# A change to a kernel

A Trainium2 kernel in Tile for eight cores. Each change is traced through the code before it is run; then its result is given, and at the end why.

## The inputs

From the reference program:

~~~python
D_MODEL = 1024
BATCH = 1
SEQ = 1024
DEPTH = 1
ATTN_W = D_MODEL // 2
N_ATTN_HEADS = 8
HEAD_DIM = ATTN_W // N_ATTN_HEADS
POOL_W = D_MODEL - ATTN_W
POOL_WINDOWS = (2, 4, 8, 16)
POOL_C = POOL_W // len(POOL_WINDOWS)
IN_COLS = 3 * ATTN_W + N_ATTN_HEADS + POOL_W
D_FF = 2816
CONV_W = 3
Q_BLOCK = 128
EPS = 1e-6
kernel_name = "hybrid_fox_pool_convffn_adaln"
_drawn_inputs = setup_float32
def setup_float32(seed: int = 0) -> dict:
    key = jax.random.key(0)
    ks = jax.random.split(key, 18)
    f32 = jnp.float32
    nrm = lambda k, shape, s: jax.random.normal(k, shape, f32) * s
    return {
        "x": nrm(ks[0], (BATCH, SEQ, D_MODEL), 1.0),
        "c": nrm(ks[1], (BATCH, D_MODEL), 1.0),
        "mod_w": nrm(ks[2], (DEPTH, D_MODEL, 6 * D_MODEL), 0.5 * D_MODEL ** -0.5),
        "mod_b": nrm(ks[3], (DEPTH, 6 * D_MODEL), 0.02),
        "norm1_g": 1.0 + nrm(ks[4], (DEPTH, D_MODEL), 0.02),
        "norm2_g": 1.0 + nrm(ks[5], (DEPTH, D_MODEL), 0.02),
        "w_in": nrm(ks[6], (DEPTH, D_MODEL, IN_COLS), D_MODEL ** -0.5),
        "b_f": jax.random.uniform(ks[7], (DEPTH, N_ATTN_HEADS), f32, 1.0, 6.0),
        "pool_w": nrm(ks[8], (DEPTH, len(POOL_WINDOWS), POOL_C, POOL_C), POOL_C ** -0.5),
        "pool_scale": 1.0 + nrm(ks[9], (DEPTH, POOL_W), 0.1),
        "w_out": nrm(ks[10], (DEPTH, ATTN_W + POOL_W, D_MODEL), (ATTN_W + POOL_W) ** -0.5),
        "ffn_up": nrm(ks[11], (DEPTH, D_MODEL, 2 * D_FF), D_MODEL ** -0.5),
        "ffn_conv_w": nrm(ks[12], (DEPTH, CONV_W, 2 * D_FF), CONV_W ** -0.5),
        "ffn_conv_b": nrm(ks[13], (DEPTH, 2 * D_FF), 0.02),
        "ffn_down": nrm(ks[14], (DEPTH, D_FF, D_MODEL), D_FF ** -0.5),
        "final_g": 1.0 + nrm(ks[15], (D_MODEL,), 0.02),
    }
def setup_float32(seed=0):
    import zlib
    import numpy as np
    out = dict(_drawn_inputs(seed))
    spreads = {}
    factors = {'norm1_g': 8.0, 'norm2_g': 8.0, 'pool_scale': 3.004, 'ffn_conv_b': 8.0, 'final_g': 2.855}
    for name, (base, spread) in spreads.items():
        noise = np.random.default_rng([zlib.crc32(name.encode()), seed]).standard_normal(out[name].shape)
        drawn = base * np.exp(spread * noise) if base else spread * noise
        out[name] = __import__('jax').numpy.asarray(drawn.astype(out[name].dtype))
    for name, factor in factors.items():
        out[name] = (out[name] * factor).astype(out[name].dtype)
    return out
def setup_inputs():
    return {k: jnp.asarray(v).astype(jnp.bfloat16) for k, v in setup_float32(0).items()}
~~~

## The kernel

This version passes the check below.

~~~python
import numpy as np
import ml_dtypes
from concourse import mybir
import concourse.bass as bass
BF = mybir.dt.bfloat16
F32 = mybir.dt.float32
A = mybir.AluOpType
AF = mybir.ActivationFunctionType
AX = mybir.AxisListType
G8 = [list(range(8))]
ALL = ("core_a", "core_b", "hbm")
NEG = -1.0e30
EPS = 1e-6
FT = ((0, 128), (128, 128), (256, 96))
def input_shard_spec():
    return {
        "w_out": (None, None, "core_a"),
        "ffn_down": (None, None, "core_a"),
        "final_g": ("core_a",),
    }
def _tables():
    k = np.arange(128)
    eye = np.eye(128, dtype=np.float32)
    sb = np.zeros((128, 384), np.float32)
    sb[:, 0:128] = eye
    sb[:, 128:256] = np.where(k[None, :] > k[:, None], NEG, 0.0)
    sb[:, 256:384] = np.where(k[:, None] > k[None, :], NEG, 0.0)
    sf = np.zeros((128, 384), np.float32)
    sf[:, 0:128] = eye
    sf[:, 128:256] = (k[:, None] <= k[None, :])
    sf[:, 256:384] = 1.0
    pb = np.zeros((8, 128, 272), np.float32)
    pf = np.zeros((8, 128, 10), np.float32)
    for r in range(8):
        w = (2, 4, 8, 16)[r // 2]
        d = k[None, :] - k[:, None]
        inside = (d >= 0) & (d < w)
        pb[r, :, 0:128] = inside / float(w) - eye
        pb[r, :, 128:256] = inside / np.minimum(k + 1, w)[None, :] - eye
        d2 = (k[None, :16] + 128) - k[:, None]
        pb[r, :, 256:272] = (d2 < w) / float(w)
        pf[r, :, 0] = 1.0 - r // 4
        pf[r, :, 1] = r // 4
        pf[r, :, 2 + r % 4] = 1.0
        pf[r, :, 6 + r % 4] = 1.0
    return sb.astype(ml_dtypes.bfloat16), sf, pb.astype(ml_dtypes.bfloat16), pf
def kernel(tc, ins, outs):
    nc = tc.nc
    ET = mybir.EngineType
    with tc.manual_schedule(engines={ET.PE, ET.Activation, ET.DVE, ET.SP}):
        _body(tc, ins, outs)
def _body(tc, ins, outs):
    nc = tc.nc
    out = outs[0][0]
    n_sb, n_sf, n_pb, n_pf = _tables()
    t_sb = nc.inline_tensor(n_sb)
    t_sf = nc.inline_tensor(n_sf)
    t_pb = nc.inline_tensor(n_pb)
    t_pf = nc.inline_tensor(n_pf)
    SYNC = mybir.DependencyInfo(mybir.DependencyClass.Sync, mybir.DependencyReason.DATA)
    def after(later, earlier):
        tc.add_manual_dep(later.ins, earlier.ins.name, SYNC, reason="load order")
    x = ins["x"][0]
    mod_w = ins["mod_w"][0].rearrange("(k p) f -> p k f", p=128)
    w_in = ins["w_in"][0].rearrange("(k p) f -> p k f", p=128)
    w_out = ins["w_out"][0]
    up = ins["ffn_up"][0].rearrange("(k p) f -> p k f", p=128)
    dma = nc.sync.dma_start
    V, S, P, TE = nc.vector, nc.scalar, nc.gpsimd, nc.tensor
    from contextlib import ExitStack
    with ExitStack() as st:
        sb = st.enter_context(tc.sbuf_pool(name="sb", bufs=1))
        wk = st.enter_context(tc.sbuf_pool(name="wk", bufs=2))
        ps = st.enter_context(tc.psum_pool(name="ps", bufs=1))
        def mm_bank(shape=(128, 512), dtype=F32):
            return ps.tile(list(shape), dtype, name="mm", tag="mm", bufs=6)
        def T(name, shape, dtype=BF, tag=None):
            return sb.tile(list(shape), dtype, name=name, tag=tag or name)
        xn = T("xn", [128, 8, 1024], tag="b16a")
        xv = x.rearrange("(t p) f -> p t f", p=128)
        vec = T("vec", [29, 128])
        mbv = T("mbv", [2, 128])
        cst = T("cst", [128, 384])
        S.dma_start(out=vec[0:8, :], in_=ins["c"][:, :].rearrange("a (k p) -> (a k) p", p=128))
        S.dma_start(out=xn[:, 0, :], in_=xv[:, 0, :])
        S.preload_act_table_set("natural_log_exp_and_others")
        dma(out=cst[:], in_=t_sb[:, :])
        pid = nc.sync.partition_id()
        mw1 = T("mw1", [128, 8, 256], tag="s4")
        for a in range(2):
            dma(out=mw1[:, 4 * a:4 * a + 4, :], in_=mod_w[:, 4 * a:4 * a + 4, bass.ds(pid * 256, 256)])
        mb = ins["mod_b"][0:1, :]
        dma(out=mbv[:], in_=mb[:, bass.ds(pid * 256, 256)].rearrange("a (k p) -> (a k) p", p=128))
        for t in range(1, 4):
            dma(out=xn[:, t, :], in_=xv[:, t, :])
        dma(out=vec[24:28, :], in_=mb[:, bass.ds(pid * 512 + 2048, 512)].rearrange("a (k p) -> (a k) p", p=128))
        dma(out=vec[8:16, :], in_=ins["norm1_g"][0:1, :].rearrange("a (k p) -> (a k) p", p=128))
        dma(out=vec[16:24, :], in_=ins["norm2_g"][0:1, :].rearrange("a (k p) -> (a k) p", p=128))
        for a in range(2):
            dma(out=vec[28:29, 64 * a:64 * a + 64], in_=ins["pool_scale"][0:1, bass.ds(pid * 64, 64)])
        win = T("win", [128, 8, 257])
        pwt = T("pwt", [128, 64])
        wug = T("wug", [128, 8, 128], tag="s2a")
        bf_b = T("bf_b", [128, 1])
        gate0 = dma(out=win[:, :, 0:64], in_=w_in[:, :, bass.ds(pid * 64, 64)])
        dma(out=win[:, :, 64:128], in_=w_in[:, :, bass.ds(pid * 64 + 512, 64)])
        dma(out=wug[:], in_=w_in[:, :, bass.ds((pid // 2) * 128 + 1544, 128)])
        dma(out=pwt[:], in_=ins["pool_w"][0][bass.ds(pid // 2, 1), :, bass.ds((pid % 2) * 64, 64)].rearrange("a c d -> (a c) d"))
        dma(out=win[:, :, 128:192], in_=w_in[:, :, bass.ds(pid * 64 + 1024, 64)])
        dma(out=win[:, :, 256:257], in_=w_in[:, :, bass.ds(pid + 1536, 1)])
        dma(out=bf_b[:], in_=ins["b_f"][0:1, bass.ds(pid, 1)].to_broadcast([128, 1]))
        cfs = T("cfs", [128, 384], F32)
        dma(out=cfs[:], in_=t_sf[:, :])
        for t in range(4, 8):
            dma(out=xn[:, t, :], in_=xv[:, t, :])
        cpb = T("cpb", [128, 272])
        dma(out=cpb[:], in_=t_pb[bass.ds(pid, 1), :, :].rearrange("a p f -> (a p) f"))
        cpf = T("cpf", [128, 10], F32)
        dma(out=cpf[:], in_=t_pf[bass.ds(pid, 1), :, :].rearrange("a p f -> (a p) f"))
        mw2 = T("mw2", [128, 8, 512], tag="b8")
        for a in range(2):
            dma(out=mw2[:, 4 * a:4 * a + 4, :], in_=mod_w[:, 4 * a:4 * a + 4, bass.ds(pid * 512 + 2048, 512)])
        wc = T("wc", [128, 8, 512])
        dma(out=wc[0:64, :, :], in_=w_out[0:512, :].rearrange("(r p) f -> p r f", p=64))
        dma(out=wc[64:128, :, :], in_=w_out[512:1024, :].rearrange("(r p) f -> p r f", p=64))
        xo = T("xo", [128, 2, 512])
        rbp = pid % 4
        chp = pid // 4
        for h in range(2):
            dma(out=xo[:, h, :], in_=x[bass.ds(rbp * 128 + h * 512, 128), bass.ds(chp * 512, 512)])
        cwn = T("cwn", [8, 352])
        for gv in range(2):
            dma(out=cwn[3 * gv:3 * gv + 3, :], in_=ins["ffn_conv_w"][0][:, bass.ds(pid * 352 + gv * 2816, 352)])
            dma(out=cwn[6 + gv:7 + gv, :], in_=ins["ffn_conv_b"][0:1, bass.ds(pid * 352 + gv * 2816, 352)])
        wup = T("wup", [128, 8, 704])
        for a in range(4):
            for gv in range(2):
                dma(out=wup[:, 2 * a:2 * a + 2, gv * 352:(gv + 1) * 352],
                    in_=up[:, 2 * a:2 * a + 2, bass.ds(pid * 352 + gv * 2816, 352)])
        fgb = T("fgb", [128, 512])
        gate1 = dma(out=fgb[:], in_=ins["final_g"][:].unsqueeze(0).to_broadcast([128, 512]))
        wd = T("wd", [128, 3, 8, 512])
        dv = ins["ffn_down"][0].rearrange("(r c) f -> c r f", c=352)
        for i, (o, m) in enumerate(FT):
            for a in range(4):
                dma(out=wd[0:m, i, 2 * a:2 * a + 2, :], in_=dv[o:o + m, 2 * a:2 * a + 2, :])
        ident, maskS, maskT = cst[:, 0:128], cst[:, 128:256], cst[:, 256:384]
        identf, tri, onesf = cfs[:, 0:128], cfs[:, 128:256], cfs[:, 256:384]
        bandm, band0, bandh = cpb[:, 0:128], cpb[:, 128:256], cpb[:, 256:272]
        sel0, sel1, pmask = cpf[:, 0:1], cpf[:, 1:2], cpf[:, 2:10]
        mixg = [T(f"mixg{h}", [128, 8, 128]) for h in range(2)]
        m2g = T("m2g", [128, 8, 4], F32)
        x1g = [T(f"x1g{h}", [128, 8, 512]) for h in range(2)]
        sqg = [T(f"sqg{h}", [128, 8], F32) for h in range(2)]
        fg = [[T(f"fg{h}{i}", [128, 8, 128]) for i in range(3)] for h in range(2)]
        fsg = [T(f"fsg{h}", [128, 8], F32) for h in range(2)]
        m1g = T("m1g", [128, 8, 2], F32)
        dsts = [m1g, m2g, *mixg, *x1g, *sqg, *fg[0], *fg[1], *fsg]
        block = tc.collective(replica_groups=G8, shared_outs=[d[:] for d in dsts], sems=16)
        cc = block.__enter__()
        s_m1, s_m2, s_mix0, s_mix1, s_x0, s_x1, s_q0, s_q1, s_y0, s_y1, *s_f = cc.sems
        late = {}
        ones_b = T("ones_b", [128, 1])
        P.memset(ones_b[:], 1.0)
        nhalf = T("nhalf", [128, 4], F32)
        P.memset(nhalf[:], -0.5)
        qa = T("qa", [128, 1024])
        ka = T("ka", [128, 1024])
        va = T("va", [128, 8, 130])
        P.memset(qa[64:128, :], 0.0)
        P.memset(ka[64:128, :], 0.0)
        P.memset(qa[64:67, :], 1.0)
        P.memset(ka[96:98, :], 1.0)
        P.memset(va[:, :, 64:65], 1.0)
        def gather(dst, src, sem, pattern="R p f -> S p R f"):
            inc = cc.remote_dma_broadcast_einops(dst, src, remote_sem=sem, repeat=pattern)
            cc.wait_inc(sem, inc, acquire=[dst])
        def a2a(dst, src, sem):
            inc = cc.remote_dma_broadcast_einops(dst, src, remote_sem=sem, rearrange="R p S f -> S p R f")
            cc.wait_inc(sem, inc, acquire=[dst])
        def mean_eps(dst, ssq):
            V.tensor_scalar(out=dst, in0=ssq, scalar1=1.0 / 1024.0, scalar2=EPS, op0=A.mult, op1=A.add)
        ctp = mm_bank([128, 8], BF)
        TE.transpose(ctp[:], vec[0:8, :], ident[0:8, 0:8])
        cs = T("cs", [128, 8], F32)
        V.tensor_copy(out=cs[:], in_=ctp[:])
        ce = T("ce", [128, 8], F32)
        S.activation(out=ce[:], in_=cs[:], func=AF.Exp, scale=-1.0)
        V.tensor_scalar(out=ce[:], in0=ce[:], scalar1=1.0, scalar2=None, op0=A.add)
        V.reciprocal(out=ce[:], in_=ce[:])
        V.tensor_tensor(out=cs[:], in0=cs[:], in1=ce[:], op=A.mult)
        cact = T("cact", [128, 8, 2])
        V.tensor_copy(out=cact[:, :, 0], in_=cs[:])
        V.tensor_tensor(out=cact[:, :, 1], in0=cs[:], in1=cact[:, :, 0], op=A.subtract)
        def matvec(name, w, n, bias):
            p = mm_bank([128, n, 2])
            for i in range(n):
                for k in range(8):
                    TE.matmul(p[:, i, :], w[:, k, i * 128:(i + 1) * 128], cact[:, k, :], start=(k == 0), stop=(k == 7))
            m = T(name, [128, n], F32)
            V.tensor_tensor(out=m[:], in0=p[:, :, 0], in1=bias, op=A.add)
            return m, V.tensor_tensor(out=m[:], in0=m[:], in1=p[:, :, 1], op=A.add)
        vecT = T("vecT", [128, 29], F32)
        xT = T("xT", [128, 8, 1024], tag="b16b")
        ssx = T("ssx", [128, 8], F32)
        rsx = T("rsx", [128, 8], F32)
        rhl = T("rhl", [128, 8, 2])
        rsb = T("rsb", [128, 1024], F32)
        def x_transpose(t):
            tp = mm_bank([128, 1024], BF)
            for k in range(8):
                TE.transpose(tp[:, k * 128:(k + 1) * 128], xn[:, t, k * 128:(k + 1) * 128], ident)
            dst = xT[:, :, t * 128:(t + 1) * 128]
            src = tp[:].rearrange("p (k f) -> p k f", k=8)
            if t % 2:
                V.tensor_copy(out=dst, in_=src)
            else:
                S.copy(out=dst, in_=src)
        def x_gram(t):
            gp = mm_bank([128, 128])
            for k in range(8):
                v = xT[:, k, t * 128:(t + 1) * 128]
                TE.matmul(gp[:], v, v, start=(k == 0), stop=(k == 7))
            junk = wk.tile([128, 128], BF, name="junk")
            V.scalar_tensor_tensor(out=junk[:], in0=gp[:], scalar=1.0, in1=ident, op0=A.mult, op1=A.mult, accum_out=ssx[:, t:t + 1])
        def x_rstd(h):
            b = slice(4 * h, 4 * h + 4)
            mean_eps(rsx[:, b], ssx[:, b])
            S.activation(out=rsx[:, b], in_=rsx[:, b], func=AF.Ln)
            S.activation(out=rsx[:, b], in_=rsx[:, b], func=AF.Exp, scale=-0.5)
            V.tensor_copy(out=rhl[:, b, 0], in_=rsx[:, b])
            V.tensor_tensor(out=rhl[:, b, 1], in0=rsx[:, b], in1=rhl[:, b, 0], op=A.subtract)
        def x_rbc(h):
            rp = mm_bank()
            for j in range(4):
                for c in range(2):
                    TE.matmul(rp[:, j * 128:(j + 1) * 128], rhl[:, 4 * h + j, c:c + 1].to_broadcast([128, 128]), ident, start=(c == 0), stop=(c == 1))
            S.copy(out=rsb[:, h * 512:(h + 1) * 512], in_=rp[:])
        wuT = T("wuT", [128, 8, 128], tag="s2b")
        def pool_weights():
            tp = mm_bank([128, 1024], BF)
            for k in range(8):
                TE.transpose(tp[:, k * 128:(k + 1) * 128], wug[:, k, :], ident)
            S.copy(out=wuT[:].rearrange("p k f -> p (k f)"), in_=tp[:])
            up_ = mm_bank([128, 8, 64])
            for k in range(8):
                TE.matmul(up_[:, k, :], wuT[:, k, :], pwt[:], start=True, stop=True)
            V.tensor_copy(out=win[:, :, 192:256], in_=up_[:])
        a1 = T("a1", [128, 8], F32)
        sh1 = T("sh1", [128, 8])
        bqk = T("bqk", [128, 1], F32)
        bq8 = T("bq8", [64, 1], F32)
        bvu = T("bvu", [128, 129], F32)
        def scale_qk():
            bqp = mm_bank([128, 1])
            for k in range(8):
                TE.matmul(bqp[:], win[:, k, 0:128], sh1[:, k:k + 1], start=(k == 0), stop=(k == 7))
            V.tensor_copy(out=bqk[:], in_=bqp[:])
            V.tensor_scalar(out=bq8[:], in0=bqk[0:64, :], scalar1=0.125, scalar2=None, op0=A.mult)
            for k in range(8):
                if k % 2:
                    S.mul(out=win[:, k, 0:128], in_=win[:, k, 0:128], mul=a1[:, k:k + 1])
                else:
                    V.tensor_scalar(out=win[:, k, 0:128], in0=win[:, k, 0:128], scalar1=a1[:, k:k + 1], scalar2=None, op0=A.mult)
        def scale_vuf():
            bvp = mm_bank([128, 129])
            for k in range(8):
                TE.matmul(bvp[:], sh1[:, k:k + 1].to_broadcast([128, 128]), win[:, k, 128:257], start=(k == 0), stop=(k == 7))
            V.tensor_copy(out=bvu[:], in_=bvp[:])
            V.tensor_tensor(out=bvu[:, 128:129], in0=bvu[:, 128:129], in1=bf_b[:], op=A.add)
            for k in range(8):
                if k % 2:
                    S.mul(out=win[:, k, 128:257], in_=win[:, k, 128:257], mul=a1[:, k:k + 1])
                else:
                    V.tensor_scalar(out=win[:, k, 128:257], in0=win[:, k, 128:257], scalar1=a1[:, k:k + 1], scalar2=None, op0=A.mult)
        zf = T("zf", [128, 8], F32)
        lf = T("lf", [128, 8], F32)
        fs = T("fs", [128, 8, 3])
        def project_qk(h):
            tok = slice(h * 512, (h + 1) * 512)
            qp = mm_bank()
            for k in range(8):
                TE.matmul(qp[:], win[:, k, 0:128], xT[:, k, tok], start=(k == 0), stop=(k == 7))
            qt = wk.tile([128, 512], F32, name="qt", bufs=1)
            V.tensor_tensor(out=qt[:], in0=qp[:], in1=rsb[:, tok], op=A.mult)
            S.activation(out=qa[0:64, tok], in_=qt[0:64, :], func=AF.Identity, bias=bq8[:], scale=0.125)
            V.tensor_scalar(out=ka[0:64, tok], in0=qt[64:128, :], scalar1=bqk[64:128, :], scalar2=None, op0=A.add)
        def project_vuf(t):
            vp = mm_bank([128, 129])
            for k in range(8):
                TE.matmul(vp[:], xT[:, k, t * 128:(t + 1) * 128], win[:, k, 128:257], start=(k == 0), stop=(k == 7))
            V.scalar_tensor_tensor(out=zf[:, t:t + 1], in0=vp[:, 128:129], scalar=rsx[:, t:t + 1], in1=bvu[:, 128:129], op0=A.mult, op1=A.add)
            V.scalar_tensor_tensor(out=va[:, t, :].rearrange("p (a f) -> p a f", a=2)[:, :, 0:64],
                                   in0=vp[:, 0:128].rearrange("p (a f) -> p a f", a=2), scalar=rsx[:, t:t + 1],
                                   in1=bvu[:, 0:128].rearrange("p (a f) -> p a f", a=2), op0=A.mult, op1=A.add)
        def forget_a(h):
            b = slice(4 * h, 4 * h + 4)
            mn = wk.tile([128, 4], F32, name="mn")
            V.tensor_scalar(out=mn[:], in0=zf[:, b], scalar1=0.0, scalar2=None, op0=A.min)
            na = wk.tile([128, 4], F32, name="na")
            V.scalar_tensor_tensor(out=na[:], in0=mn[:], scalar=2.0, in1=zf[:, b], op0=A.mult, op1=A.subtract)
            S.activation(out=na[:], in_=na[:], func=AF.Exp)
            S.activation(out=na[:], in_=na[:], func=AF.Ln, bias=1.0)
            V.tensor_tensor(out=lf[:, b], in0=mn[:], in1=na[:], op=A.subtract)
        def forget_b(h):
            b = slice(4 * h, 4 * h + 4)
            fp = mm_bank([128, 4])
            TE.matmul(fp[:], tri, lf[:, b], start=True, stop=False)
            for t in range(4 * h + 3):
                o = max(0, t + 1 - 4 * h)
                TE.matmul(fp[:, o:4], onesf, lf[:, t:t + 1].to_broadcast([128, 4 - o]), start=False, stop=(t == 4 * h + 2))
            nf = wk.tile([128, 4], F32, name="nf")
            V.tensor_scalar(out=fs[:, b, 0], in0=fp[:], scalar1=-1.0, scalar2=None, op0=A.mult)
            V.scalar_tensor_tensor(out=nf[:], in0=fp[:], scalar=-1.0, in1=fs[:, b, 0], op0=A.mult, op1=A.subtract)
            V.tensor_copy(out=fs[:, b, 1], in_=nf[:])
            V.tensor_tensor(out=fs[:, b, 2], in0=nf[:], in1=fs[:, b, 1], op=A.subtract)
        def forget_c(h):
            tp = mm_bank()
            for j in range(4):
                TE.matmul(tp[64:67, j * 128:(j + 1) * 128], fs[:, 4 * h + j, :], ident, start=True, stop=True)
            S.copy(out=ka[64:67, h * 512:(h + 1) * 512], in_=tp[64:67, :])
        mix = [T(f"mix{h}", [128, 2, 512]) for h in range(2)]
        mneg = T("mneg", [128, 2, 8], F32)
        mhl = T("mhl", [128, 8, 2])
        pTs = [None, None]
        def pool_part(h):
            pp = mm_bank()
            for j in range(4):
                t = 4 * h + j
                TE.matmul(pp[64:128, j * 128:(j + 1) * 128], va[:, t, 65:129], band0 if t == 0 else bandm, start=True, stop=(t == 0))
                if t > 0:
                    TE.matmul(pp[64:128, j * 128:j * 128 + 16], va[:, t - 1, 65:129], bandh, start=False, stop=True)
            S.activation(out=mix[h][64:128, 0, :], in_=pp[64:128, :], func=AF.Identity, bias=0.0, scale=vecT[64:128, 28:29])
            P.tensor_copy(out=mix[h][64:128, 1, :], in_=mix[h][64:128, 0, :])
        def s_rows(i):
            n = (i + 1) * 128
            for c, c0 in enumerate(range(0, n, 512)):
                c1 = min(n, c0 + 512)
                sn = mm_bank()
                TE.matmul(sn[:, 0:c1 - c0], qa[0:67, i * 128:(i + 1) * 128], ka[0:67, c0:c1], start=True, stop=c1 != n)
                if c1 == n:
                    TE.matmul(sn[:, i * 128 - c0:n - c0], ident, maskS, start=False, stop=True)
                V.tensor_reduce(out=mneg[:, c, i:i + 1], in_=sn[:, 0:c1 - c0], axis=AX.X, op=A.max, negate=True)
        def s_max(h):
            hb = slice(4 * h, 4 * h + 4)
            if h:
                V.tensor_tensor(out=mneg[:, 0, hb], in0=mneg[:, 0, hb], in1=mneg[:, 1, hb], op=A.min)
            V.tensor_copy(out=mhl[:, hb, 0], in_=mneg[:, 0, hb])
            V.tensor_tensor(out=mhl[:, hb, 1], in0=mneg[:, 0, hb], in1=mhl[:, hb, 0], op=A.subtract)
        def s_max_t(h):
            tp = mm_bank()
            for j in range(4):
                TE.matmul(tp[96:98, j * 128:(j + 1) * 128], mhl[:, 4 * h + j, :], ident, start=True, stop=True)
            V.tensor_copy(out=qa[96:98, h * 512:(h + 1) * 512], in_=tp[96:98, :])
        def s_cols(h, j):
            if pTs[h] is None:
                pTs[h] = T(f"pT{h}", [128, 4 * h + 4, 512], tag=("pT0", "b8")[h])
            lo = max(j - 4 * h, 0) * 128
            sp = ps.tile([128, 512], F32, name="sp", tag="sp", bufs=2)
            TE.matmul(sp[:, lo:512], ka[0:98, j * 128:(j + 1) * 128], qa[0:98, h * 512 + lo:(h + 1) * 512], start=True, stop=(j < 4 * h))
            if j >= 4 * h:
                TE.matmul(sp[:, lo:lo + 128], ident, maskT, start=False, stop=True)
            S.activation(out=pTs[h][:, j, lo:512], in_=sp[:, lo:512], func=AF.Exp)
        def attn_out(h):
            pv = mm_bank([128, 4, 65])
            for qi in range(4):
                for j in range(4 * h + qi + 1):
                    TE.matmul(pv[:, qi, :], pTs[h][:, j, qi * 128:(qi + 1) * 128], va[:, j, 0:65], start=(j == 0), stop=(j == 4 * h + qi))
            rc = wk.tile([128, 4, 1], F32, name="rc")
            V.reciprocal(out=rc[:], in_=pv[:, :, 64:65])
            at = wk.tile([128, 4, 64], BF, name="at")
            V.tensor_tensor(out=at[:], in0=pv[:, :, 0:64], in1=rc[:].to_broadcast([128, 4, 64]), op=A.mult)
            return at
        def attn_mix(h, at):
            tp2 = mm_bank([64, 512], BF)
            for qi in range(4):
                TE.transpose(tp2[:, qi * 128:(qi + 1) * 128], at[:, qi, :], ident)
            V.tensor_copy(out=mix[h][0:64, 0, :], in_=tp2[:])
            S.copy(out=mix[h][0:64, 1, :], in_=tp2[:])
            a2a(mixg[h][:], mix[h][:].rearrange("p c (r f) -> p (c r) f", r=4), (s_mix0, s_mix1)[h])
        m2v = m2g[:].rearrange("p r i -> p (r i)")
        g1 = T("g1", [128, 4], F32)
        g2 = T("g2", [128, 4], F32)
        a2o = T("a2o", [128, 4], F32)
        a2 = T("a2", [128, 8], F32)
        sh2 = T("sh2", [128, 8])
        def pick(t, lo, hi):
            V.tensor_scalar(out=t[:], in0=lo, scalar1=sel0, scalar2=None, op0=A.mult)
            V.scalar_tensor_tensor(out=t[:], in0=hi, scalar=sel1, in1=t[:], op0=A.mult, op1=A.add)
        def mod2():
            pick(g1, m2v[:, 0:4], m2v[:, 4:8])
            V.scalar_tensor_tensor(out=a2[:], in0=m2v[:, 16:24], scalar=1.0, in1=vecT[:, 16:24], op0=A.add, op1=A.mult)
            pick(a2o, a2[:, 0:4], a2[:, 4:8])
            pick(g2, m2v[:, 24:28], m2v[:, 28:32])
            V.tensor_copy(out=sh2[:], in_=m2v[:, 8:16])
        def mod2_g2b():
            gp = mm_bank()
            g2b = late["g2b"] = T("g2b", [128, 512], F32, tag="s2a")
            for ct in range(4):
                TE.matmul(gp[:, ct * 128:(ct + 1) * 128], g2[:, ct:ct + 1].to_broadcast([128, 128]), identf, start=True, stop=True)
            S.copy(out=g2b[:], in_=gp[:])
        def x_own():
            xoT = late["xoT"] = T("xoT", [128, 2, 4, 128], tag="s2b")
            for h in range(2):
                tp = mm_bank([128, 4, 128], BF)
                for ct in range(4):
                    TE.transpose(tp[:, ct, :], xo[:, h, ct * 128:(ct + 1) * 128], ident)
                S.copy(out=xoT[:, h, :, :], in_=tp[:])
        x1n = T("x1n", [128, 2, 512], F32, tag="s4")
        x1fs = [None, None]
        def mix_out(h):
            x1f = x1fs[h] = wk.tile([128, 4, 128], F32, name="x1f", bufs=2)
            x1b = wk.tile([128, 4, 128], BF, name="x1b", bufs=2)
            sq = wk.tile([128, 4, 128], BF, name="sq", bufs=2)
            for ct in range(4):
                op = mm_bank([128, 128])
                for r in range(8):
                    TE.matmul(op[:], wc[:, r, ct * 128:(ct + 1) * 128], mixg[h][:, r, :], start=(r == 0), stop=(r == 7))
                V.scalar_tensor_tensor(out=x1f[:, ct, :], in0=op[:], scalar=g1[:, ct:ct + 1], in1=late["xoT"][:, h, ct, :], op0=A.mult, op1=A.add)
                w = V.tensor_scalar(out=x1b[:, ct, :], in0=x1f[:, ct, :], scalar1=a2o[:, ct:ct + 1], scalar2=None, op0=A.mult)
                S.activation(out=sq[:, ct, :], in_=x1f[:, ct, :], func=AF.Square)
            gather(x1g[h][:], x1b[:].rearrange("p c f -> p (c f)"), (s_x0, s_x1)[h])
            sqp = mm_bank([128, 1])
            for ct in range(4):
                TE.matmul(sqp[:], sq[:, ct, :], ones_b[:], start=(ct == 0), stop=(ct == 3))
            sqs = wk.tile([128, 1], F32, name="sqs")
            V.tensor_copy(out=sqs[:], in_=sqp[:])
            gather(sqg[h][:].unsqueeze(2), sqs[:], (s_q0, s_q1)[h])
            return w
        def x1_nat(h):
            tp = mm_bank()
            for ct in range(4):
                TE.transpose(tp[:, ct * 128:(ct + 1) * 128], x1fs[h][:, ct, :], identf)
            S.copy(out=x1n[:, h, :], in_=tp[:])
        def ktile(h, k):
            return x1g[h][:].rearrange("p (c r) (t f) -> p c t r f", c=2, t=4)[:, k // 4, k % 4]
        def norm2(h):
            s4 = wk.tile([128, 4], F32, name="s4")
            V.tensor_tensor(out=s4[:], in0=sqg[h][:, 0:4], in1=sqg[h][:, 4:8], op=A.add)
            mean_eps(s4[:], s4[:])
            rb16 = wk.tile([128, 4], BF, name="rb16")
            if h == 0:
                S.activation(out=s4[:], in_=s4[:], func=AF.Ln)
                S.activation(out=rb16[:], in_=s4[:], func=AF.Exp, scale=-0.5)
            else:
                P.tensor_tensor(out=s4[:], in0=s4[:], in1=nhalf[:], op=A.pow)
                V.tensor_copy(out=rb16[:], in_=s4[:])
            rp = mm_bank()
            for b in range(4):
                TE.matmul(rp[:, b * 128:(b + 1) * 128], rb16[:, b:b + 1].to_broadcast([128, 128]), ident, start=True, stop=True)
            rs = wk.tile([128, 512], BF, name="rs")
            S.copy(out=rs[:], in_=rp[:])
            for k in range(8):
                src = ktile(h, k)
                V.tensor_tensor(out=src, in0=src, in1=rs[:].rearrange("p (r f) -> p r f", r=4), op=A.mult)
        cwf = T("cwf", [128, 3, 8], F32)
        nb = T("nb", [128, 3, 2], F32)
        cbb = T("cbb", [128, 3, 2], F32)
        at_ = T("a", [128, 3, 2, 1026])
        def ffn_consts():
            cp = mm_bank([128, 3, 8], BF)
            bp = mm_bank([128, 3, 2])
            for i, (o, m) in enumerate(FT):
                TE.transpose(cp[0:m, i, :], cwn[:, o:o + m], ident[0:8, 0:8])
            for i, (o, m) in enumerate(FT):
                for gv in range(2):
                    for k in range(8):
                        TE.matmul(bp[0:m, i, gv:gv + 1], wup[:, k, gv * 352 + o:gv * 352 + o + m], sh2[:, k:k + 1], start=(k == 0), stop=(k == 7))
            for sl, m in ((slice(0, 2), 128), (slice(2, 3), 96)):
                n = sl.stop - sl.start
                V.tensor_copy(out=cwf[0:m, sl, :], in_=cp[0:m, sl, :])
                V.tensor_scalar(out=nb[0:m, sl, :], in0=bp[0:m, sl, :], scalar1=-1.0, scalar2=None, op0=A.mult)
                V.tensor_reduce(out=cbb[0:m, sl, :], in_=cwf[0:m, sl, 0:6].rearrange("p i (g j) -> p i g j", g=2), axis=AX.X, op=A.add)
                V.tensor_tensor(out=cbb[0:m, sl, :], in0=cbb[0:m, sl, :], in1=bp[0:m, sl, :], op=A.mult)
                V.tensor_tensor(out=cbb[0:m, sl, :], in0=cbb[0:m, sl, :], in1=cwf[0:m, sl, 6:8], op=A.add)
                V.tensor_copy(out=at_[0:m, sl, :, 0:2], in_=nb[0:m, sl, :].unsqueeze(3).to_broadcast([m, n, 2, 2]))
        def ffn_up(h, i):
            o, m = FT[i]
            cv = []
            for gv in range(2):
                p = mm_bank()
                for k in range(8):
                    TE.matmul(p[0:m, :], wup[:, k, gv * 352 + o:gv * 352 + o + m], ktile(h, k), start=(k == 0), stop=(k == 7))
                a = at_[:, i, gv, :]
                s = 2 + h * 512
                S.copy(out=a[0:m, s:s + 512], in_=p[0:m, :])
                t0 = wk.tile([128, 512], BF, name="t0")
                S.activation(out=t0[0:m, :], in_=p[0:m, :], func=AF.Identity, bias=cbb[0:m, i, gv:gv + 1], scale=cwf[0:m, i, 3 * gv + 2:3 * gv + 3])
                t1 = wk.tile([128, 512], BF, name="t1")
                V.scalar_tensor_tensor(out=t1[0:m, :], in0=a[0:m, s - 1:s + 511], scalar=cwf[0:m, i, 3 * gv + 1:3 * gv + 2], in1=t0[0:m, :], op0=A.mult, op1=A.add)
                t2 = wk.tile([128, 512], BF, name=f"t2{gv}")
                V.scalar_tensor_tensor(out=t2[0:m, :], in0=a[0:m, s - 2:s + 510], scalar=cwf[0:m, i, 3 * gv:3 * gv + 1], in1=t1[0:m, :], op0=A.mult, op1=A.add)
                cv.append(t2)
            th = wk.tile([128, 512], BF, name="th")
            S.activation(out=th[0:m, :], in_=cv[0][0:m, :], func=AF.Silu)
            at = wk.tile([128, 2, 512], BF, name="act", bufs=3)
            V.tensor_tensor(out=at[0:m, 0, :], in0=th[0:m, :], in1=cv[1][0:m, :], op=A.mult)
            P.tensor_copy(out=at[0:m, 1, :], in_=at[0:m, 0, :])
            a2a(fg[h][i][0:m], at[0:m].rearrange("p c (r f) -> p (c r) f", r=4), s_f[3 * h + i])
        ygt = T("yg", [128, 2, 8, 512], tag="b16a")
        yg = [ygt[:, h] for h in range(2)]
        x2s = [None, None]
        def ffn_down(h):
            p = mm_bank()
            n = 0
            for i, (o, m) in enumerate(FT):
                for r in range(8):
                    TE.matmul(p[:], fg[h][i][0:m, r, :], wd[0:m, i, r, :], start=(n == 0), stop=(n == 23))
                    n += 1
            x2 = x2s[h] = wk.tile([128, 512], F32, name="x2", bufs=2)
            V.tensor_tensor(out=x2[:], in0=p[:], in1=late["g2b"][:], op=A.mult)
            V.tensor_tensor(out=x2[:], in0=x2[:], in1=x1n[:, h, :], op=A.add)
            ss = wk.tile([128, 1], F32, name="ss")
            junk = wk.tile([128, 512], BF, name="junk2")
            S.activation(out=junk[:], in_=x2[:], func=AF.Square, accum_out=ss[:])
            gather(fsg[h][:].unsqueeze(2), ss[:], (s_y0, s_y1)[h])
        def final(h):
            pm = wk.tile([128, 8], F32, name="pm")
            rs = wk.tile([128, 1], F32, name="rsf")
            V.tensor_tensor(out=pm[:], in0=fsg[h][:], in1=pmask, op=A.mult)
            V.tensor_reduce(out=rs[:], in_=pm[:], axis=AX.X, op=A.add)
            mean_eps(rs[:], rs[:])
            P.tensor_tensor(out=rs[:], in0=rs[:], in1=nhalf[:, 0:1], op=A.pow)
            yo = wk.tile([128, 512], BF, name="yo", bufs=2)
            V.scalar_tensor_tensor(out=yo[:], in0=x2s[h][:], scalar=rs[:], in1=fgb[:], op0=A.mult, op1=A.mult)
            with tc.collective(replica_groups=G8, shared_outs=[yg[h]], sems=1, stream=f"y{h}") as cy:
                inc = cy.remote_dma_broadcast_einops(yg[h], yo[:], remote_sem=cy.sems[0], repeat="R p f -> S p R f")
                cy.wait_inc(cy.sems[0], inc, acquire=[yg[h]])
            for ch in range(2):
                ov = out[h * 512:(h + 1) * 512, ch * 512:(ch + 1) * 512].rearrange("(r p) f -> p r f", p=128)
                dma(out=ov, in_=yg[h][:, 4 * ch:4 * ch + 4, :])
        x_transpose(0)
        btp = mm_bank([128, 2], BF)
        TE.transpose(btp[:], mbv[:], ident[0:2, 0:2])
        mbT = T("mbT", [128, 2], F32)
        V.tensor_copy(out=mbT[:], in_=btp[:])
        m1, m1w = matvec("m1", mw1, 2, mbT[:])
        after(gate0, m1w)
        gather(m1g[:], m1[:], s_m1)
        x_gram(0)
        x_transpose(1)
        x_transpose(2)
        x_gram(1)
        vtp = mm_bank([128, 29], BF)
        TE.transpose(vtp[:], vec[:, :], ident[0:29, 0:29])
        V.tensor_copy(out=vecT[:], in_=vtp[:])
        x_transpose(3)
        x_gram(2)
        m1v = m1g[:].rearrange("p r i -> p (r i)")
        V.scalar_tensor_tensor(out=a1[:], in0=m1v[:, 8:16], scalar=1.0, in1=vecT[:, 8:16], op0=A.add, op1=A.mult)
        V.tensor_copy(out=sh1[:], in_=m1v[:, 0:8])
        x_gram(3)
        x_rstd(0)
        scale_qk()
        x_rbc(0)
        project_qk(0)
        pool_weights()
        scale_vuf()
        for t in range(4):
            project_vuf(t)
        forget_a(0)
        x_transpose(4)
        forget_b(0)
        x_transpose(5)
        x_gram(4)
        forget_c(0)
        x_transpose(6)
        x_gram(5)
        for i in range(4):
            s_rows(i)
        x_transpose(7)
        x_gram(6)
        s_max(0)
        x_gram(7)
        x_rstd(1)
        s_max_t(0)
        x_rbc(1)
        for j in range(4):
            s_cols(0, j)
        project_qk(1)
        pool_part(0)
        at0 = attn_out(0)
        attn_mix(0, at0)
        for t in range(4, 8):
            project_vuf(t)
        forget_a(1)
        m2, m2w = matvec("m2", mw2, 4, vecT[:, 24:28])
        gather(m2g[:], m2[:], s_m2)
        forget_b(1)
        x_own()
        forget_c(1)
        for i in range(4, 8):
            s_rows(i)
        mod2()
        s_max(1)
        pool_part(1)
        mix_out(0)
        s_max_t(1)
        for j in range(8):
            s_cols(1, j)
        ffn_consts()
        at1 = attn_out(1)
        attn_mix(1, at1)
        norm2(0)
        S.preload_act_table_set("silu_and_others")
        x1_nat(0)
        ffn_up(0, 0)
        mix_out(1)
        after(gate1, cc.last_trigger)
        mod2_g2b()
        ffn_up(0, 1)
        x1_nat(1)
        ffn_up(0, 2)
        norm2(1)
        ffn_up(1, 0)
        ffn_up(1, 1)
        ffn_up(1, 2)
        ffn_down(0)
        ffn_down(1)
        block.__exit__(None, None, None)
        final(0)
        final(1)
~~~

## The check

Each version is built for the chip and then run in the instruction-level simulator with its race detector on. The run must end, and the outputs must be finite and agree with the reference within bounds. A version can fail by a data race, a semaphore race, a deadlock, NaN or inf, wrong values, a read of memory that it has not written, or a refusal by the build. The simulator fills memory that was never written with NaN and refuses most reads of bytes that still belong to an earlier tile. Tile gives a tile its slot at its first write; tiles of one tag take their slots in the order in which the code first writes them, while other ready work may be reordered; a deadlock over slots is found when the kernel is built. The race detector takes semaphore waits and drains, with what follows from them, as order. Queue order serves between TensorE's matmuls and transposes, except in the row-tile case below; on another engine it does not order a compute instruction's write after an earlier compute instruction's read, whatever the distance. It also counts as data races, when nothing orders them, two engines on one PSUM bank and 32-partition quadrant, reads included; two matmuls from different row tiles of one tiling mode into one bank and quadrant; and two Pool instructions in which different Q7 cores both read or both write the same 16 partitions, the cores being counted from each operand's start partition. A wait on an engine's compute instruction covers its earlier compute instructions. Most reads of SBUF or PSUM bytes last written under another tensor's name are refused, padding included.

## Change 1, to the kernel above

~~~diff
--- before.py
+++ after.py
@@ -2,6 +2,7 @@
 import ml_dtypes
 from concourse import mybir
 import concourse.bass as bass
+from concourse.replica_groups import get_cc_xor_peer_info
 BF = mybir.dt.bfloat16
 F32 = mybir.dt.float32
 A = mybir.AluOpType
@@ -47,7 +48,7 @@
 def kernel(tc, ins, outs):
     nc = tc.nc
     ET = mybir.EngineType
-    with tc.manual_schedule(engines={ET.PE, ET.Activation, ET.DVE, ET.SP}):
+    with tc.manual_schedule(engines={ET.PE, ET.Activation, ET.DVE, ET.SP, ET.Pool}):
         _body(tc, ins, outs)
 def _body(tc, ins, outs):
     nc = tc.nc
@@ -91,7 +92,12 @@
             dma(out=mw1[:, 4 * a:4 * a + 4, :], in_=mod_w[:, 4 * a:4 * a + 4, bass.ds(pid * 256, 256)])
         mb = ins["mod_b"][0:1, :]
         dma(out=mbv[:], in_=mb[:, bass.ds(pid * 256, 256)].rearrange("a (k p) -> (a k) p", p=128))
-        for t in range(1, 4):
+        pwt = T("pwt", [128, 64])
+        wug = T("wug", [128, 8, 128], tag="s2a")
+        dma(out=xn[:, 1, :], in_=xv[:, 1, :])
+        dma(out=wug[:], in_=w_in[:, :, bass.ds((pid // 2) * 128 + 1544, 128)])
+        dma(out=pwt[:], in_=ins["pool_w"][0][bass.ds(pid // 2, 1), :, bass.ds((pid % 2) * 64, 64)].rearrange("a c d -> (a c) d"))
+        for t in range(2, 4):
             dma(out=xn[:, t, :], in_=xv[:, t, :])
         dma(out=vec[24:28, :], in_=mb[:, bass.ds(pid * 512 + 2048, 512)].rearrange("a (k p) -> (a k) p", p=128))
         dma(out=vec[8:16, :], in_=ins["norm1_g"][0:1, :].rearrange("a (k p) -> (a k) p", p=128))
@@ -99,13 +105,9 @@
         for a in range(2):
             dma(out=vec[28:29, 64 * a:64 * a + 64], in_=ins["pool_scale"][0:1, bass.ds(pid * 64, 64)])
         win = T("win", [128, 8, 257])
-        pwt = T("pwt", [128, 64])
-        wug = T("wug", [128, 8, 128], tag="s2a")
         bf_b = T("bf_b", [128, 1])
         gate0 = dma(out=win[:, :, 0:64], in_=w_in[:, :, bass.ds(pid * 64, 64)])
         dma(out=win[:, :, 64:128], in_=w_in[:, :, bass.ds(pid * 64 + 512, 64)])
-        dma(out=wug[:], in_=w_in[:, :, bass.ds((pid // 2) * 128 + 1544, 128)])
-        dma(out=pwt[:], in_=ins["pool_w"][0][bass.ds(pid // 2, 1), :, bass.ds((pid % 2) * 64, 64)].rearrange("a c d -> (a c) d"))
         dma(out=win[:, :, 128:192], in_=w_in[:, :, bass.ds(pid * 64 + 1024, 64)])
         dma(out=win[:, :, 256:257], in_=w_in[:, :, bass.ds(pid + 1536, 1)])
         dma(out=bf_b[:], in_=ins["b_f"][0:1, bass.ds(pid, 1)].to_broadcast([128, 1]))
@@ -121,8 +123,8 @@
         for a in range(2):
             dma(out=mw2[:, 4 * a:4 * a + 4, :], in_=mod_w[:, 4 * a:4 * a + 4, bass.ds(pid * 512 + 2048, 512)])
         wc = T("wc", [128, 8, 512])
-        dma(out=wc[0:64, :, :], in_=w_out[0:512, :].rearrange("(r p) f -> p r f", p=64))
-        dma(out=wc[64:128, :, :], in_=w_out[512:1024, :].rearrange("(r p) f -> p r f", p=64))
+        for a in range(2):
+            dma(out=wc[64 * a:64 * a + 64, :, :], in_=w_out[512 * a:512 * a + 512, :].rearrange("(r p) f -> p r f", p=64))
         xo = T("xo", [128, 2, 512])
         rbp = pid % 4
         chp = pid // 4
@@ -153,15 +155,20 @@
         x1g = [T(f"x1g{h}", [128, 8, 512]) for h in range(2)]
         sqg = [T(f"sqg{h}", [128, 8], F32) for h in range(2)]
         fg = [[T(f"fg{h}{i}", [128, 8, 128]) for i in range(3)] for h in range(2)]
-        fsg = [T(f"fsg{h}", [128, 8], F32) for h in range(2)]
         m1g = T("m1g", [128, 8, 2], F32)
-        dsts = [m1g, m2g, *mixg, *x1g, *sqg, *fg[0], *fg[1], *fsg]
+        ygt = T("yg", [128, 2, 8, 257], F32, tag="yg")
+        yg = [ygt[:, h] for h in range(2)]
+        dsts = [ygt, m1g, m2g, *mixg, *x1g, *sqg, *fg[0], *fg[1]]
         block = tc.collective(replica_groups=G8, shared_outs=[d[:] for d in dsts], sems=16)
+        zz = T("zz", [128, 512])
+        V.memset(zz[:], 0.0)
+        P.memset(yg[0], 0.0)
+        V.memset(yg[1], 0.0)
         cc = block.__enter__()
         s_m1, s_m2, s_mix0, s_mix1, s_x0, s_x1, s_q0, s_q1, s_y0, s_y1, *s_f = cc.sems
         late = {}
         ones_b = T("ones_b", [128, 1])
-        P.memset(ones_b[:], 1.0)
+        V.memset(ones_b[:], 1.0)
         nhalf = T("nhalf", [128, 4], F32)
         P.memset(nhalf[:], -0.5)
         qa = T("qa", [128, 1024])
@@ -180,6 +187,11 @@
             cc.wait_inc(sem, inc, acquire=[dst])
         def mean_eps(dst, ssq):
             V.tensor_scalar(out=dst, in0=ssq, scalar1=1.0 / 1024.0, scalar2=EPS, op0=A.mult, op1=A.add)
+        def warm(n):
+            for _ in range(n):
+                wp = mm_bank()
+                TE.matmul(wp[:], zz[:, 0:128], zz[:], start=True, stop=True)
+        warm(3)
         ctp = mm_bank([128, 8], BF)
         TE.transpose(ctp[:], vec[0:8, :], ident[0:8, 0:8])
         cs = T("cs", [128, 8], F32)
@@ -242,6 +254,7 @@
             for k in range(8):
                 TE.transpose(tp[:, k * 128:(k + 1) * 128], wug[:, k, :], ident)
             S.copy(out=wuT[:].rearrange("p k f -> p (k f)"), in_=tp[:])
+        def pool_weights_b():
             up_ = mm_bank([128, 8, 64])
             for k in range(8):
                 TE.matmul(up_[:, k, :], wuT[:, k, :], pwt[:], start=True, stop=True)
@@ -456,8 +469,8 @@
         cwf = T("cwf", [128, 3, 8], F32)
         nb = T("nb", [128, 3, 2], F32)
         cbb = T("cbb", [128, 3, 2], F32)
-        at_ = T("a", [128, 3, 2, 1026])
         def ffn_consts():
+            at_ = late["a"] = T("a", [128, 3, 2, 1026], tag="b16b")
             cp = mm_bank([128, 3, 8], BF)
             bp = mm_bank([128, 3, 2])
             for i, (o, m) in enumerate(FT):
@@ -474,32 +487,37 @@
                 V.tensor_tensor(out=cbb[0:m, sl, :], in0=cbb[0:m, sl, :], in1=bp[0:m, sl, :], op=A.mult)
                 V.tensor_tensor(out=cbb[0:m, sl, :], in0=cbb[0:m, sl, :], in1=cwf[0:m, sl, 6:8], op=A.add)
                 V.tensor_copy(out=at_[0:m, sl, :, 0:2], in_=nb[0:m, sl, :].unsqueeze(3).to_broadcast([m, n, 2, 2]))
-        def ffn_up(h, i):
+        cvs = {}
+        def up_mm(h, i, gv):
             o, m = FT[i]
-            cv = []
-            for gv in range(2):
-                p = mm_bank()
-                for k in range(8):
-                    TE.matmul(p[0:m, :], wup[:, k, gv * 352 + o:gv * 352 + o + m], ktile(h, k), start=(k == 0), stop=(k == 7))
-                a = at_[:, i, gv, :]
-                s = 2 + h * 512
-                S.copy(out=a[0:m, s:s + 512], in_=p[0:m, :])
-                t0 = wk.tile([128, 512], BF, name="t0")
-                S.activation(out=t0[0:m, :], in_=p[0:m, :], func=AF.Identity, bias=cbb[0:m, i, gv:gv + 1], scale=cwf[0:m, i, 3 * gv + 2:3 * gv + 3])
-                t1 = wk.tile([128, 512], BF, name="t1")
-                V.scalar_tensor_tensor(out=t1[0:m, :], in0=a[0:m, s - 1:s + 511], scalar=cwf[0:m, i, 3 * gv + 1:3 * gv + 2], in1=t0[0:m, :], op0=A.mult, op1=A.add)
-                t2 = wk.tile([128, 512], BF, name=f"t2{gv}")
-                V.scalar_tensor_tensor(out=t2[0:m, :], in0=a[0:m, s - 2:s + 510], scalar=cwf[0:m, i, 3 * gv:3 * gv + 1], in1=t1[0:m, :], op0=A.mult, op1=A.add)
-                cv.append(t2)
+            p = mm_bank()
+            for k in range(8):
+                TE.matmul(p[0:m, :], wup[:, k, gv * 352 + o:gv * 352 + o + m], ktile(h, k), start=(k == 0), stop=(k == 7))
+            return p
+        def up_conv(h, i, gv, p):
+            o, m = FT[i]
+            a = late["a"][:, i, gv, :]
+            s = 2 + h * 512
+            S.copy(out=a[0:m, s:s + 512], in_=p[0:m, :])
+            t0 = wk.tile([128, 512], BF, name="t0")
+            S.activation(out=t0[0:m, :], in_=p[0:m, :], func=AF.Identity, bias=cbb[0:m, i, gv:gv + 1], scale=cwf[0:m, i, 3 * gv + 2:3 * gv + 3])
+            t1 = wk.tile([128, 512], BF, name="t1")
+            V.scalar_tensor_tensor(out=t1[0:m, :], in0=a[0:m, s - 1:s + 511], scalar=cwf[0:m, i, 3 * gv + 1:3 * gv + 2], in1=t0[0:m, :], op0=A.mult, op1=A.add)
+            t2 = wk.tile([128, 512], BF, name=f"t2{gv}")
+            V.scalar_tensor_tensor(out=t2[0:m, :], in0=a[0:m, s - 2:s + 510], scalar=cwf[0:m, i, 3 * gv:3 * gv + 1], in1=t1[0:m, :], op0=A.mult, op1=A.add)
+            cvs[gv] = t2
+        def up_act(h, i):
+            o, m = FT[i]
             th = wk.tile([128, 512], BF, name="th")
-            S.activation(out=th[0:m, :], in_=cv[0][0:m, :], func=AF.Silu)
+            S.activation(out=th[0:m, :], in_=cvs[0][0:m, :], func=AF.Silu)
             at = wk.tile([128, 2, 512], BF, name="act", bufs=3)
-            V.tensor_tensor(out=at[0:m, 0, :], in0=th[0:m, :], in1=cv[1][0:m, :], op=A.mult)
+            V.tensor_tensor(out=at[0:m, 0, :], in0=th[0:m, :], in1=cvs[1][0:m, :], op=A.mult)
             P.tensor_copy(out=at[0:m, 1, :], in_=at[0:m, 0, :])
             a2a(fg[h][i][0:m], at[0:m].rearrange("p c (r f) -> p (c r) f", r=4), s_f[3 * h + i])
-        ygt = T("yg", [128, 2, 8, 512], tag="b16a")
-        yg = [ygt[:, h] for h in range(2)]
-        x2s = [None, None]
+        def ffn_up(h, i):
+            for gv in range(2):
+                up_conv(h, i, gv, up_mm(h, i, gv))
+            up_act(h, i)
         def ffn_down(h):
             p = mm_bank()
             n = 0
@@ -507,29 +525,42 @@
                 for r in range(8):
                     TE.matmul(p[:], fg[h][i][0:m, r, :], wd[0:m, i, r, :], start=(n == 0), stop=(n == 23))
                     n += 1
-            x2 = x2s[h] = wk.tile([128, 512], F32, name="x2", bufs=2)
+            x2 = wk.tile([128, 512], F32, name="x2", bufs=1)
             V.tensor_tensor(out=x2[:], in0=p[:], in1=late["g2b"][:], op=A.mult)
             V.tensor_tensor(out=x2[:], in0=x2[:], in1=x1n[:, h, :], op=A.add)
-            ss = wk.tile([128, 1], F32, name="ss")
+            yo = wk.tile([128, 257], F32, name="yo", bufs=2)
             junk = wk.tile([128, 512], BF, name="junk2")
-            S.activation(out=junk[:], in_=x2[:], func=AF.Square, accum_out=ss[:])
-            gather(fsg[h][:].unsqueeze(2), ss[:], (s_y0, s_y1)[h])
+            S.activation(out=junk[:], in_=x2[:], func=AF.Square, accum_out=yo[:, 256:257])
+            V.tensor_tensor(out=yo[:, 0:256].bitcast(BF), in0=x2[:], in1=fgb[:], op=A.mult)
+            to_root(h, yo)
+        def to_root(h, yo):
+            arrivals = {}
+            for arm in tc.SwitchCoreId([mybir.EngineType.Pool], n=512):
+                rank = arm.logical % 8
+                root = arm.logical - rank
+                if root not in arrivals:
+                    arrivals[root] = sum(get_cc_xor_peer_info(root + r, r, node_id_4=arm.node_id_4).peer_dma_mask.bit_count() for r in range(8))
+                to = get_cc_xor_peer_info(arm.logical, rank, node_id_4=arm.node_id_4)
+                cc.remote_dma(yg[h][:, rank, :], yo[:], remote_sem=(s_y0, s_y1)[h], pid=to.peer_pid, routing_id=to.peer_routing_id, dma_engine_mask=to.peer_dma_mask)
+                if rank == 0:
+                    cc.wait_inc((s_y0, s_y1)[h], arrivals[root], acquire=[yg[h]])
         def final(h):
-            pm = wk.tile([128, 8], F32, name="pm")
-            rs = wk.tile([128, 1], F32, name="rsf")
-            V.tensor_tensor(out=pm[:], in0=fsg[h][:], in1=pmask, op=A.mult)
-            V.tensor_reduce(out=rs[:], in_=pm[:], axis=AX.X, op=A.add)
+            rs = wk.tile([128, 4], F32, name="rsf")
+            V.tensor_tensor(out=rs[:], in0=yg[h][:, 0:4, 256], in1=yg[h][:, 4:8, 256], op=A.add)
             mean_eps(rs[:], rs[:])
-            P.tensor_tensor(out=rs[:], in0=rs[:], in1=nhalf[:, 0:1], op=A.pow)
-            yo = wk.tile([128, 512], BF, name="yo", bufs=2)
-            V.scalar_tensor_tensor(out=yo[:], in0=x2s[h][:], scalar=rs[:], in1=fgb[:], op0=A.mult, op1=A.mult)
-            with tc.collective(replica_groups=G8, shared_outs=[yg[h]], sems=1, stream=f"y{h}") as cy:
-                inc = cy.remote_dma_broadcast_einops(yg[h], yo[:], remote_sem=cy.sems[0], repeat="R p f -> S p R f")
-                cy.wait_inc(cy.sems[0], inc, acquire=[yg[h]])
-            for ch in range(2):
-                ov = out[h * 512:(h + 1) * 512, ch * 512:(ch + 1) * 512].rearrange("(r p) f -> p r f", p=128)
-                dma(out=ov, in_=yg[h][:, 4 * ch:4 * ch + 4, :])
+            S.activation(out=rs[:], in_=rs[:], func=AF.Ln)
+            S.activation(out=rs[:], in_=rs[:], func=AF.Exp, scale=-0.5)
+            for r in (0, 4, 1, 5, 2, 6, 3, 7):
+                y = yg[h][:, r, 0:256].bitcast(BF)
+                o = late["o"][:, h, r, :]
+                if r in (4, 6, 7):
+                    S.mul(out=o, in_=y, mul=rs[:, r % 4:r % 4 + 1])
+                else:
+                    V.tensor_scalar(out=o, in0=y, scalar1=rs[:, r % 4:r % 4 + 1], scalar2=None, op0=A.mult)
+                t = h * 512 + (r % 4) * 128
+                dma(out=out[t:t + 128, (r // 4) * 512:(r // 4) * 512 + 512], in_=o)
         x_transpose(0)
+        warm(3)
         btp = mm_bank([128, 2], BF)
         TE.transpose(btp[:], mbv[:], ident[0:2, 0:2])
         mbT = T("mbT", [128, 2], F32)
@@ -539,22 +570,23 @@
         gather(m1g[:], m1[:], s_m1)
         x_gram(0)
         x_transpose(1)
+        pool_weights()
+        x_gram(1)
         x_transpose(2)
-        x_gram(1)
+        pool_weights_b()
         vtp = mm_bank([128, 29], BF)
         TE.transpose(vtp[:], vec[:, :], ident[0:29, 0:29])
         V.tensor_copy(out=vecT[:], in_=vtp[:])
+        x_gram(2)
         x_transpose(3)
-        x_gram(2)
         m1v = m1g[:].rearrange("p r i -> p (r i)")
         V.scalar_tensor_tensor(out=a1[:], in0=m1v[:, 8:16], scalar=1.0, in1=vecT[:, 8:16], op0=A.add, op1=A.mult)
         V.tensor_copy(out=sh1[:], in_=m1v[:, 0:8])
         x_gram(3)
         x_rstd(0)
+        x_rbc(0)
         scale_qk()
-        x_rbc(0)
         project_qk(0)
-        pool_weights()
         scale_vuf()
         for t in range(4):
             project_vuf(t)
@@ -578,45 +610,54 @@
         for j in range(4):
             s_cols(0, j)
         project_qk(1)
+        m2, m2w = matvec("m2", mw2, 4, vecT[:, 24:28])
+        gather(m2g[:], m2[:], s_m2)
         pool_part(0)
         at0 = attn_out(0)
+        project_vuf(4)
+        project_vuf(5)
         attn_mix(0, at0)
-        for t in range(4, 8):
-            project_vuf(t)
+        project_vuf(6)
+        project_vuf(7)
         forget_a(1)
-        m2, m2w = matvec("m2", mw2, 4, vecT[:, 24:28])
-        gather(m2g[:], m2[:], s_m2)
+        x_own()
+        mod2()
         forget_b(1)
-        x_own()
+        mod2_g2b()
         forget_c(1)
+        mix_out(0)
         for i in range(4, 8):
             s_rows(i)
-        mod2()
         s_max(1)
         pool_part(1)
-        mix_out(0)
+        ffn_consts()
         s_max_t(1)
-        for j in range(8):
+        for j in range(4):
             s_cols(1, j)
-        ffn_consts()
+        norm2(0)
+        for j in range(4, 8):
+            s_cols(1, j)
+        S.preload_act_table_set("silu_and_others")
         at1 = attn_out(1)
+        x1_nat(0)
         attn_mix(1, at1)
-        norm2(0)
-        S.preload_act_table_set("silu_and_others")
-        x1_nat(0)
         ffn_up(0, 0)
         mix_out(1)
         after(gate1, cc.last_trigger)
-        mod2_g2b()
         ffn_up(0, 1)
+        p = up_mm(0, 2, 0)
         x1_nat(1)
-        ffn_up(0, 2)
         norm2(1)
+        up_conv(0, 2, 0, p)
+        up_conv(0, 2, 1, up_mm(0, 2, 1))
+        up_act(0, 2)
         ffn_up(1, 0)
         ffn_up(1, 1)
         ffn_up(1, 2)
+        S.preload_act_table_set("natural_log_exp_and_others")
+        late["o"] = T("o", [128, 2, 8, 512], tag="b16a")
         ffn_down(0)
+        final(0)
         ffn_down(1)
+        final(1)
         block.__exit__(None, None, None)
-        final(0)
-        final(1)
~~~

### Trace

1. Hunks in diff order.
   - A peer-info import is added, and Pool joins the manual schedule.
   - The `wug` and `pwt` loads move ahead of `gate0`. The `wc` loads become a loop.
   - `fsg` goes. `ygt` becomes [128,2,8,257] F32 under its own tag and joins the main block's `shared_outs`. It is memset before `__enter__`.
   - `zz` and `warm` are new; the tiles in `warm` are on tag `mm`. `ones_b` moves to Vector.
   - `pool_weights` splits in two. Tile `a` moves to tag `b16b`, and `ffn_up` splits in three.
   - `ffn_down` builds `yo` [128,257] F32 and sends it to one root on `s_y0`/`s_y1`. `final` normalises on arrival into `o` on tag `b16a`.
   - The main sequence is reordered.

2. Do the early loads still land before use? `gate0` waits for `m1w`, which needs `mw1`, `mbv`, `cact` and `cst`, all issued earlier on SP or Activation. `wug` and `pwt` now precede the gate, so their wait is shorter. `pool_weights_b` writes `win[:, :, 192:256]`. The DMAs write 0:192 and 256:257, so the columns are disjoint. `scale_vuf` reads 128:257 after both. The `wc` loop gives 0:64 from rows 0:512 and 64:128 from rows 512:1024, as the two lines did. Closed.

3. Could `warm` hurt? `zz` is written by `V.memset(zz[:], 0.0)` before the matmuls. Each output is 512 fp32, one 2 KiB bank, with `start=True`. Nothing reads these tiles, so they release after their matmul. Six `mm` plus two `sp` banks still make eight.

4. Shared tags.
   - `b16b`: `xT` takes 16384 bytes and `a` takes 3·2·1026·2 = 12312. The first write of `a` is in `ffn_consts`, after `project_vuf(7)`, the last reader of `xT`.
   - `b16a`: `xn` is last read in `x_transpose(7)`. `o` is 2·8·512·2 = 16384 bytes, first written in `final(0)`.
   - `s2a`: `g2b` follows `wug`, read long before. `s2b`: `xoT` follows `wuT`, last read in `pool_weights_b`.
   - `b8`: `pT1` follows `mw2`, whose matvec now comes earlier than `s_cols(1,0)`.

   None of these tags has a later tile written before the earlier one's last reader in program order.

5. Does `a` expose old `xT` bytes? For h=0, s=2. The reads cover columns 0:514; the carry columns 0:2 come from `ffn_consts` and 2:514 from `S.copy`. For h=1, s=514, and the reads from 512 use h=0's final two columns. Partitions are 0:128 for i=0,1 and 0:96 for i=2, on both writer and reader. `ffn_up(0,0)` follows `ffn_consts`, so `late["a"]` exists.

6. Space needs a sum.
   - Pool `sb`, large items: b16a 16384, b16b 16384, yg 16448, wd 24576, x1g 16384, fg 12288, wup 11264, b8 8192, wc 8192, s4 4096, win 4112, mixg 4096, mix 4096, pT0 4096, rsb 4096. That is 154704.
   - Mid items: s2a 2048, s2b 2048, xo 2048, qa 2048, ka 2048, va 2080, cfs 1536, fgb 1024, zz 1024, cst 768, cwn 704, cpb 544, bvu 516, vec 256, mbv 256, pwt 128, m2g 128, vecT 116. That is 19320.
   - The remaining small tiles come to about 916, giving about 174940.
   - Pool `wk`: act 6144, x1f 4096, t20 and t21 4096, yo 2056, eight 2048-byte groups (x1b, sq, rs, t0, t1, th, junk2, qt) 16384, x2 2048, at 1024, junk 512, the rest about 216. That is 36576.
   - Together about 211516. Padding each tile to 32 bytes adds some 740, about 212256. The Trainium skill puts usable SBUF at about 208 KiB per partition, or 212992. It fits by under 1 KiB. The `x2` cut to one buffer and the move of `a` are what make room.

7. PSUM slots in the reordered tail: `p = up_mm(0, 2, 0)` is held over `x1_nat(1)` and `norm2(1)`, which take one `mm` tile each. With `p`, that is at most three of six slots. No circular wait.

8. With one `x2` buffer, `ffn_down(1)` overwrites `x2` after `junk` and the `yo` product of h=0 have read it. None of those readers depends on h=1, so there is no cycle. `yo` has two buffers, one per half.

9. Can in-order Pool deadlock? If waits for arrivals sit on Pool, its order is m1, m2, mix0, x0, q0, mix1, f00, x1, q1, f01, f02, f10 and on. Every core has the same order, and each send precedes its own wait. Inputs to a send depend only on earlier arrivals: `ffn_up(0,0)` needs x0 and q0, `mix_out(1)` needs mix1, `norm2(1)` needs x1 and q1. At the end only rank 0 waits on `s_y0`. The others go on to `s_y1`, and rank 0's second send needs nothing past its first arrival. `gate1` waits for a q1 trigger, and only `fgb`, `wd` and output DMAs stand behind it on SP.

10. Can a remote `yo` meet the memset of `yg`? `V.memset(yg[1], 0.0)` precedes the Vector writes of `m1`, whose completion the m1 send needs. `P.memset(yg[0], 0.0)` precedes Pool's `tensor_copy` into `mix[0][64:128, 1, :]`, and the a2a of mix0 needs that. Each core receives root's m1 and mix0 before it can form `yo`, so both memsets are ordered before the remote writes. The memsets also stand before `block.__enter__()`.

11. Routing and counts. A core with `rank = logical % 8` sends to its xor peer `logical ^ rank`, which is root, into `yg[h][:, rank, :]`. Trips: rank 0 to itself, rank 3 to 3^3=0, rank 7 to 7^7=0. Slots are disjoint. The root waits for the sum of the eight mask bit counts, computed from the same function and arguments as the senders'. The code of `remote_dma` and `SwitchCoreId` is left out; its increment per mask bit cannot be confirmed here.

12. On non-root cores `final` reads the memset zeros: 0 + EPS, Ln, Exp give about 1000, and 0·1000 = 0. It is finite and never unwritten. Those cores write zeros to `out`, where the old kernel wrote the full result on each. Which core's output is compared is not in the printed lines. The root's output is complete.

13. Arithmetic at the root. The sum of squares is taken from `x2` before `fgb`. Column 256 of r and r+4 are the two channel halves of token block r%4, matching `rbp` and `chp`. Output rows are h·512 + (r%4)·128 and columns (r//4)·512, as before. The bitcast of 256 fp32 gives 512 bf16 in and out. One added bf16 rounding is small. `yo` is fully written: 0:256 by Vector, 256 by the accumulator.

14. Table sets: all Silu work ends with `ffn_up(1, 2)`, then `natural_log_exp_and_others` is loaded before Ln and Exp. `S.mul` with a per-partition operand is a legal scale on ScalarE, and the new Pool operand `yg[0]` is SBUF.

15. Weighing. No certain fault is found. The riskiest new access is the root's read of `yg[h]`, which `cc.wait_inc((s_y0, s_y1)[h], arrivals[root], acquire=[yg[h]])` closes. Residual risks are zeros on non-root cores, then the tight SBUF sum, then the unseen switch helper. The forecast is a pass.

Verdict before the run: it passes the check (chance of passing: 69 in 100).

### Result

The version passed the check.

## Why change 1 passed

A near version read memory that it had not written, or went out of bounds:

~~~text
concourse.bass_interp.WorkerFailure: Worker process crashed during simulation: 3 (exit code 1), 4 (exit code 1), 7 (exit code 1)
Worker 3 raised RuntimeError: Attempt to read data for sbuf tensor yg_204 (id: 39) accessed memory that's uninitialized
(The other workers' errors are in this exception's `raised`, and on stderr.)
~~~

From that version to this one:

~~~diff
--- before.py
+++ after.py
@@ -161,4 +161,8 @@
         dsts = [ygt, m1g, m2g, *mixg, *x1g, *sqg, *fg[0], *fg[1]]
         block = tc.collective(replica_groups=G8, shared_outs=[d[:] for d in dsts], sems=16)
+        zz = T("zz", [128, 512])
+        V.memset(zz[:], 0.0)
+        P.memset(yg[0], 0.0)
+        V.memset(yg[1], 0.0)
         cc = block.__enter__()
         s_m1, s_m2, s_mix0, s_mix1, s_x0, s_x1, s_q0, s_q1, s_y0, s_y1, *s_f = cc.sems
@@ -166,6 +170,4 @@
         ones_b = T("ones_b", [128, 1])
         V.memset(ones_b[:], 1.0)
-        zz = T("zz", [128, 512])
-        V.memset(zz[:], 0.0)
         nhalf = T("nhalf", [128, 4], F32)
         P.memset(nhalf[:], -0.5)
~~~

`to_root` sends each core's `yo` only to the group's root, into `yg[h][:, rank, :]`, but `final` runs on all eight cores. Its first read is `in0=yg[h][:, 0:4, 256], in1=yg[h][:, 4:8, 256]`. On the seven other cores no send ever lands in `yg`, and `cc.wait_inc` under `if rank == 0` supplies no data there. Only `P.memset(yg[0], 0.0)` and `V.memset(yg[1], 0.0)` write those bytes. `final` then computes 0 + EPS, a finite factor near 1000, and zeros in `o`.

The near version lacked these two lines, and worker 3 stopped on a read of `yg_204` that was uninitialized. Workers 3, 4 and 7, the ones named, are all non-root. The message names no instruction; likely it is that first `tensor_tensor` in `final(0)`. The hunk also moves `zz`, which is not the tensor named. The deciding rule, that memory must be written before it is read, comes from the check and the message.

In the kernel before the change, a `repeat=` broadcast filled `yg[h]` on every core. Here the memsets are also ordered before the peers' writes: the root's m1 send follows the Vector memset, its mix0 send follows Pool's, and no peer can form `yo` without both. Placing them after `__enter__` was not run.

On a chip. No chip run of this version is shown, and a pass in the simulator leaves that open.

The trace in hindsight. Step 12 decided it: the non-root cores read "the memset zeros", finite and written; step 10 gave the order against remote writes.

Step 5 is false: "The reads cover columns 0:514" should be 0:513, since the two slices are 0:512 and 1:513. Its conclusion stands.

Step 15 named the root's read as riskiest; the near run broke on a non-root read, which it listed only as a residual. Step 9 rested on an assumption that waits sit on Pool; by default `cc.wait_inc` executes nothing there. Step 11 rested on left-out code. The pass settles the space fit, the arrival counts, and that zeros from non-root cores are accepted by the check.

To carry over. When a broadcast to every core becomes a send to one root while the consumer still runs on all cores, check which instruction writes the receive buffer on the cores that receive nothing, and that it is ordered before the root's incoming writes.
